# A change to a kernel

A Trainium2 kernel in Tile for eight cores. Each change is traced through the code before it is run; then its result is given, and at the end why.

## The inputs

From the reference program:

~~~python
D_MODEL = 1024
BATCH = 1
SEQ = 512
DEPTH = 2
HEAD_DIM = 64
N_HEADS_A = D_MODEL // (2 * HEAD_DIM)
N_HEADS_B = D_MODEL // (2 * HEAD_DIM)
N_KV_B = N_HEADS_B // 4
N_HEADS_C = D_MODEL // HEAD_DIM
WINDOW_B = 128
DILATION_PAIRS = ((128, 1), (512, 4), (2048, 16))
BLOCK = 128
D_FF = 4 * D_MODEL
EPS = 1e-6
EVEN_IN_WIDTH = 3 * N_HEADS_A * HEAD_DIM + N_HEADS_B * HEAD_DIM + 2 * N_KV_B * HEAD_DIM
EVEN_MIX_WIDTH = (N_HEADS_A + N_HEADS_B) * HEAD_DIM
ODD_IN_WIDTH = 3 * N_HEADS_C * HEAD_DIM + N_HEADS_C
ODD_MIX_WIDTH = N_HEADS_C * HEAD_DIM
kernel_name = "hybrid_dilated_swa_sink_fox_sqrelu"
_drawn_inputs = setup_float32
def setup_float32(seed: int = 0) -> dict:
    key = jax.random.key(0)
    ks = jax.random.split(key, 18)
    n_even = (DEPTH + 1) // 2
    n_odd = DEPTH // 2
    d = D_MODEL
    def nrm(k, shape, fan_in):
        return jax.random.normal(k, shape, jnp.float32) * fan_in ** -0.5
    def gain(k, shape):
        return 1.0 + 0.02 * jax.random.normal(k, shape, jnp.float32)
    return {
        "x": jax.random.normal(ks[0], (BATCH, SEQ, d), jnp.float32),
        "g_mix": gain(ks[1], (DEPTH, d)),
        "g_mlp": gain(ks[2], (DEPTH, d)),
        "w_in_even": nrm(ks[3], (n_even, d, EVEN_IN_WIDTH), d),
        "a_q_gain": gain(ks[4], (n_even, HEAD_DIM)),
        "a_k_gain": gain(ks[5], (n_even, HEAD_DIM)),
        "b_q_gain": gain(ks[6], (n_even, HEAD_DIM)),
        "b_k_gain": gain(ks[7], (n_even, HEAD_DIM)),
        "b_sinks": 0.5 * jax.random.normal(ks[8], (n_even, N_HEADS_B), jnp.float32),
        "w_out_even": nrm(ks[9], (n_even, EVEN_MIX_WIDTH, d), EVEN_MIX_WIDTH),
        "w_in_odd": nrm(ks[10], (n_odd, d, ODD_IN_WIDTH), d),
        "b_forget": jax.random.uniform(ks[11], (n_odd, N_HEADS_C), jnp.float32, 2.0, 6.0),
        "c_q_gain": gain(ks[12], (n_odd, HEAD_DIM)),
        "c_k_gain": gain(ks[13], (n_odd, HEAD_DIM)),
        "w_out_odd": nrm(ks[14], (n_odd, ODD_MIX_WIDTH, d), ODD_MIX_WIDTH),
        "w_up": nrm(ks[15], (DEPTH, d, D_FF), d),
        "w_down": nrm(ks[16], (DEPTH, D_FF, d), D_FF),
    }
def setup_float32(seed=0):
    import zlib
    import numpy as np
    out = dict(_drawn_inputs(seed))
    spreads = {}
    factors = {'g_mix': 4.632,
     'a_q_gain': 8.0,
     'a_k_gain': 8.0,
     'b_q_gain': 8.0,
     'b_k_gain': 8.0,
     'c_q_gain': 8.0,
     'c_k_gain': 8.0,
     'b_sinks': 64.0}
    for name, (base, spread) in spreads.items():
        noise = np.random.default_rng([zlib.crc32(name.encode()), seed]).standard_normal(out[name].shape)
        drawn = base * np.exp(spread * noise) if base else spread * noise
        out[name] = __import__('jax').numpy.asarray(drawn.astype(out[name].dtype))
    for name, factor in factors.items():
        out[name] = (out[name] * factor).astype(out[name].dtype)
    return out
def setup_inputs():
    return {k: jnp.asarray(v).astype(jnp.bfloat16) for k, v in setup_float32(0).items()}
~~~

## The kernel

This version passes the check below.

~~~python
import math
import numpy as np
import ml_dtypes
from concourse import bass, mybir
ALL = ("core_a", "core_b", "hbm")
F32 = mybir.dt.float32
BF = mybir.dt.bfloat16
FP = mybir.dt.float16
FR = mybir.dt.float32r
ALU = mybir.AluOpType
AF = mybir.ActivationFunctionType
EPS = 1e-6
NEG = -1.0e30
BIG = 3.0e38
def input_shard_spec():
    return {
        "g_mlp": (None, ALL),
        "w_out_even": (None, None, ALL),
        "w_out_odd": (None, None, ALL),
        "w_up": (None, None, ALL),
        "w_down": (None, ALL, None),
    }
def _tables():
    p = np.arange(128)[:, None]
    ta = np.full((8, 128, 512), NEG, np.float32)
    tb = np.full((8, 128, 256), NEG, np.float32)
    da = 384 + p - np.arange(512)[None, :]
    db = 128 + p - np.arange(256)[None, :]
    mult = np.zeros(da.shape)
    mult += (da >= 0) & (da <= 128)
    mult += (da >= 0) & (da % 4 == 0) & (da <= 512)
    mult += (da >= 0) & (da % 16 == 0) & (da <= 2048)
    ok = mult > 0
    okb = (db >= 0) & (db < 128)
    slopes = 2.0 ** (-8.0 * np.arange(1, 17) / 16)
    for c in range(8):
        ta[c][ok] = (np.log(np.maximum(mult, 1)) - slopes[8 + c] * da)[ok]
        tb[c][okb] = (-slopes[c] * db)[okb]
    return ta, tb
def _consts():
    c = np.zeros((128, 896), np.float32)
    c[:, 0:128] = np.eye(128)
    c[0:64, 128:192] = 1.0
    c[64:128, 192:256] = 1.0
    q, k = np.arange(128)[:, None], np.arange(128)[None, :]
    c[:, 256:384] = np.where(k > q, NEG, 0.0)
    c[:, 384:512] = np.where(q <= k, 1.0, 0.0)
    c[:, 512:896] = 1.0
    return c.astype(ml_dtypes.bfloat16)
def kernel(tc, ins, outs):
    nc = tc.nc
    out = outs[0]
    ta_np, tb_np = _tables()
    ta_d = nc.inline_tensor(ta_np, name="tab_a")
    tb_d = nc.inline_tensor(tb_np, name="tab_b")
    cst_d = nc.inline_tensor(_consts(), name="cst")
    G = [list(range(8))]
    with tc.sbuf_pool(name="sb", bufs=1) as sb, tc.psum_pool(name="ps", bufs=1) as ps:
        def T(shape, dt, name):
            return sb.tile(shape, dt, name=name)
        def W(shape, dt, tag, bufs):
            return sb.tile(shape, dt, name=tag, tag=tag, bufs=bufs)
        def mm():
            return ps.tile([128, 512], F32, name="mm", tag="mm", bufs=3)
        def sc():
            return ps.tile([128, 512], F32, name="sc", tag="sc", bufs=3)
        def tp(dt=BF):
            return ps.tile([128, 8, 128], dt, name="sc", tag="sc", bufs=3)
        def sm():
            return ps.tile([128, 512], F32, name="sm", tag="sm", bufs=2)
        x = ins["x"][0]
        xt = W([128, 4, 1024], BF, "big", 1)
        cst = T([128, 896], BF, "cst")
        rows = T([16, 128], BF, "rows")
        nc.sync.dma_start(out=rows[0:8, :], in_=ins["g_mix"][0].rearrange("(a b) -> a b", a=8))
        nc.scalar.dma_start(out=cst[:, 0:256], in_=cst_d[:, 0:256])
        for t in range(2):
            nc.scalar.dma_start(out=xt[:, t, :], in_=x[t * 128:(t + 1) * 128, :])
        nc.scalar.preload_act_table_set("natural_log_exp_and_others")
        pid = nc.sync.partition_id()
        ident = cst[:, 0:128]
        bdones = cst[:, 128:256]
        maskneg = cst[:, 256:384]
        trione = cst[:, 384:896]
        w0 = W([128, 8, 384], BF, "win", 1)
        we = ins["w_in_even"][0].rearrange("(kt p) n -> p kt n", p=128)
        kv = nc.s_assert_within(pid >> 2, 0, 1, skip_runtime_bounds_check_because="the core index is below 8")
        def load_w0(*sl):
            for lo, off in sl:
                nc.sync.dma_start(out=w0[:, :, lo:lo + 64], in_=we[:, :, bass.ds(off, 64)])
        load_w0((0, pid * 64), (64, pid * 64 + 1536), (128, pid * 64 + 512), (192, kv * 64 + 2048))
        for t in range(2, 4):
            nc.sync.dma_start(out=xt[:, t, :], in_=x[t * 128:(t + 1) * 128, :])
        load_w0((256, pid * 64 + 1024), (320, kv * 64 + 2176))
        rows2 = T([16, 128], BF, "rows2")
        nc.gpsimd.dma_start(out=rows2[0:2, :], in_=ins["g_mlp"][:, :])
        for r, (a, b) in enumerate((("a_q_gain", "b_q_gain"), ("a_k_gain", "b_k_gain"))):
            nc.gpsimd.dma_start(out=rows2[3 + r:4 + r, 0:64], in_=ins[a][:, :])
            nc.gpsimd.dma_start(out=rows2[3 + r:4 + r, 64:128], in_=ins[b][:, :])
        for r, a in enumerate(("c_q_gain", "c_k_gain")):
            nc.gpsimd.dma_start(out=rows2[5 + r:6 + r, :].rearrange("a (o n) -> a o n", o=2), in_=ins[a][:, :].rearrange("a (o n) -> a o n", o=1).to_broadcast([1, 2, 64]))
        TA = T([128, 512], F32, "TA")
        TB = T([128, 256], F32, "TB")
        sinkr = T([128, 1], BF, "sinkr")
        nc.sync.dma_start(out=rows2[2:3, :], in_=ins["g_mix"][1:2, bass.ds(pid * 128, 128)])
        nc.sync.dma_start(out=sinkr[:], in_=ins["b_sinks"][:, bass.ds(pid, 1)].partition_broadcast(128).rearrange("p a b -> p (a b)"))
        nc.sync.dma_start(out=TA[:], in_=ta_d[bass.ds(pid, 1)].rearrange("a p k -> (a p) k"))
        nc.sync.dma_start(out=TB[:], in_=tb_d[bass.ds(pid, 1)].rearrange("a p k -> (a p) k"))
        xc = T([128, 4, 128], BF, "xc")
        nc.sync.dma_start(out=xc[:], in_=x[:, bass.ds(pid * 128, 128)].rearrange("(t p) d -> p t d", p=128))
        wo0 = T([128, 8, 128], BF, "wo0")
        woe = ins["w_out_even"][0]
        for i in range(2):
            nc.sync.dma_start(out=wo0[i * 64:(i + 1) * 64], in_=woe[i * 512:(i + 1) * 512, :].rearrange("(r p) n -> p r n", p=64))
        wu, wd = [], []
        def load_mlp(l):
            u = T([128, 8, 512], BF, "wu0") if l == 0 else W([128, 8, 512], BF, "big", 1)
            d = T([128, 4, 1024], BF, "wd0") if l == 0 else W([128, 4, 1024], BF, "big2", 1)
            wu.append(u)
            wd.append(d)
            us_, ds_ = ins["w_up"][l].rearrange("(kt p) n -> p kt n", p=128), ins["w_down"][l].rearrange("(kt p) n -> p kt n", p=128)
            nu, nd = (8, 1) if l == 0 else (2, 1)
            return [(u[:, i:i + nu, :], us_[:, i:i + nu, :]) for i in range(0, 8, nu)] + \
                [(d[:, i:i + nd, :], ds_[:, i:i + nd, :]) for i in range(0, 4, nd)]
        later = []
        def feed(ap):
            if later:
                dst, src = later.pop(0)
                nc.gpsimd.tensor_copy(dst[:, 0, 0:1], ap)
                nc.sync.dma_start(out=dst, in_=src)
        first = load_mlp(0)
        nc.sync.dma_start(out=first[0][0], in_=first[0][1])
        nc.sync.dma_start(out=cst[:, 256:896], in_=cst_d[:, 256:896])
        epsb = T([128, 1], F32, "epsb")
        nc.vector.memset(epsb[:], EPS)
        eps2b = T([128, 1], F32, "eps2b")
        nc.vector.memset(eps2b[:], EPS * EPS)
        eps8 = T([8, 128], BF, "eps8")
        nc.vector.memset(eps8[:], EPS * 64.0 / 1024.0)
        wz = T([128, 256], BF, "wz")
        nc.vector.memset(wz[:], 0.0)
        onesc = T([128, 1], BF, "onesc")
        nc.vector.memset(onesc[:], 1.0)
        ones8 = T([8, 128], F32, "ones8")
        nc.vector.memset(ones8[:], 1.0)
        NH, HT = 2, 256
        yall = [[T([128, 8, HT], FP, f"yall{l}{h}") for h in range(NH)] for l in range(2)]
        x1all = [[T([128, 8, HT], BF, f"x1all{l}{h}") for h in range(NH)] for l in range(2)]
        prt = [[T([128, 8, HT], BF, f"prt{l}{h}") for h in range(NH - l)] for l in range(2)]
        ss1 = [[T([8, HT], F32, f"ss1_{l}{h}") for h in range(NH)] for l in range(2)]
        x2all = [T([128, 8, HT], FP, f"x2all{h}") for h in range(NH)]
        ss2 = [T([8, HT], F32, f"ss2_{h}") for h in range(NH)]
        oall = T([128, 2, 8, 128], BF, "oall")
        prc = [T([128, 8, 128], BF, f"prc{c}") for c in range(2)]
        oac = [T([128, 8, 128], BF, f"oac{c}") for c in range(2)]
        shared = [t[:] for t in (*yall[0], *yall[1], *x1all[0], *x1all[1], *prt[0], *prt[1],
                                 *ss1[0], *ss1[1], *x2all, *ss2, oall, *prc, *oac)]
        with tc.collective(replica_groups=G, shared_outs=shared, sems=len(shared)) as cc:
            sems = iter(cc.sems)
            def bcast(dst, src, **kw):
                s = next(sems)
                inc = cc.remote_dma_broadcast_einops(dst[:], src[:], remote_sem=s, **kw)
                cc.wait_inc(s, inc, acquire=[dst[:]])
            wh = T([128, 8, 384], FP, "wh")
            wl = T([128, 8, 256], FP, "wl")
            gc = T([128, 16], F32, "gc")
            gsm = T([128, 3, 8], F32, "gsm")
            gt = T([128, 2, 8], F32, "gt")
            gq = T([128, 2], F32, "gq")
            nsink = T([128, 1], F32, "nsink")
            bdr = T([128, 128], FR, "bdr")
            ident16 = T([128, 128], FP, "ident16")
            xres = [T([128, HT], F32, f"xres{h}") for h in range(NH)]
            xg = [T([128, HT], F32, f"xg{h}") for h in range(NH)]
            def gains_first():
                gp = tp()
                nc.tensor.transpose(gp[:, 0, 0:8], rows[0:8, :], ident[0:8, 0:8])
                nc.vector.tensor_copy(gsm[:, 2, :], gp[:, 0, 0:8])
                nc.vector.tensor_scalar(gt[:, 0, :], gsm[:, 2, :], 2097153.0, None, ALU.mult)
                nc.vector.tensor_tensor(gt[:, 1, :], gt[:, 0, :], gsm[:, 2, :], ALU.subtract)
                nc.vector.tensor_tensor(gsm[:, 0, :], gt[:, 0, :], gt[:, 1, :], ALU.subtract)
                nc.vector.tensor_tensor(gsm[:, 1, :], gsm[:, 2, :], gsm[:, 0, :], ALU.subtract)
            def fold():
                for m in range(2):
                    for kt in range(8):
                        cs = slice(m * 128, m * 128 + 128)
                        nc.vector.tensor_scalar(wh[:, kt, cs], w0[:, kt, cs], gsm[:, 0, kt:kt + 1], None, ALU.mult)
                        if kt == 7:
                            nc.vector.tensor_scalar(wl[:, kt, cs], w0[:, kt, cs], gsm[:, 1, kt:kt + 1], None, ALU.mult)
                        elif kt >= 5:
                            nc.gpsimd.tensor_scalar(wl[:, kt, cs], w0[:, kt, cs], gsm[:, 1, kt:kt + 1], None, ALU.mult)
                        else:
                            nc.scalar.activation(wl[:, kt, cs], w0[:, kt, cs], AF.Copy, scale=gsm[:, 1, kt:kt + 1])
                for kt in range(8):
                    last = nc.vector.tensor_scalar(wh[:, kt, 256:384], w0[:, kt, 256:384], gsm[:, 2, kt:kt + 1], None, ALU.mult)
                return last
            def gains_rest():
                gp = tp()
                nc.tensor.transpose(gp[:, 0, 0:7], rows2[0:7, :], ident[0:7, 0:7])
                nc.vector.tensor_copy(gc[:, 8:15], gp[:, 0, 0:7])
                nc.vector.tensor_scalar(gq[:], gc[:, 11:15:2], 0.125, None, ALU.mult)
                nc.vector.tensor_scalar(nsink[:], sinkr[:], -1.0, None, ALU.mult)
            def residual(h):
                r = tp()
                for i in range(2):
                    nc.tensor.transpose(r[:, i, :], xc[:, 2 * h + i, :], ident)
                nc.vector.tensor_copy(xres[h][:], r[:, 0:2, :])
                nc.scalar.activation(xg[h][:], xres[h][:], AF.Copy, scale=gc[:, 8:9])
            qT = [T([128, 512], (F32, FP)[l], f"qT{l}") for l in range(2)]
            kT = [T([128, 512], (F32, FP)[l], f"kT{l}") for l in range(2)]
            V = [T([128, 4, 128], FP, f"V{l}") for l in range(2)]
            rst0 = [T([128, 2], F32, f"rst{h}") for h in range(NH)]
            e0 = [T([128, 2], BF, f"e0{h}") for h in range(NH)]
            ncum = T([128, 2, 512], F32, "ncum")
            lhi = T([128, 4, 2], BF, "lhi")
            llo = T([128, 4, 2], BF, "llo")
            xT0w = W([128, 4, 1024], BF, "big2", 1)
            xT0 = [xT0w[:, 2 * h:2 * h + 2, :].rearrange("p a (k t) -> p (a k) t", t=HT) for h in range(NH)]
            marks = {}
            def prep_t(h):
                for g in range(2):
                    p = tp()
                    for i in range(2):
                        for k in range(4):
                            nc.tensor.transpose(p[:, 2 * k + i, :], xt[:, 2 * h + i, (4 * g + k) * 128:(4 * g + k + 1) * 128], ident)
                        yield
                    dst = xT0[h][:, 4 * g:4 * g + 4, :]
                    src = p[:].rearrange("p (k i) t -> p k (i t)", k=4)
                    if g == 0 or h == 1:
                        nc.vector.tensor_copy(dst, src)
                    else:
                        nc.scalar.copy(dst, src)
            def prep_s(h):
                ssx = T([128, 2], F32, f"ssx{h}")
                for i in range(2):
                    t = 2 * h + i
                    junk = W([128, 8, HT], BF, "snd", 2)[:, 0:4, :].rearrange("p a b -> p (a b)")
                    if i == 1:
                        nc.scalar.activation(junk, xt[:, t, :], AF.Square, accum_out=ssx[:, i:i + 1])
                    else:
                        nc.vector.tensor_tensor_reduce(junk, xt[:, t, :], xt[:, t, :], 1.0, 0.0, ALU.mult, ALU.add, ssx[:, i:i + 1])
                nc.vector.tensor_scalar(e0[h][:], ssx[:], EPS / 16.0, 64.0 * EPS * EPS, ALU.mult, ALU.add)
                nc.scalar.activation(rst0[h][:], ssx[:], AF.Ln, bias=epsb[:], scale=1.0 / 1024)
                nc.scalar.activation(rst0[h][:], rst0[h][:], AF.Exp, scale=-0.5)
            def qkv(l, h, xT, w):
                nv = 128 if l == 0 else 130
                qk = [mm(), mm()]
                vv = mm()
                sq = W([128, 512], FR, "sq", 2)
                rs = W([128, 512], F32, "rs", 2)
                hs = slice(2 * h, 2 * h + 2)
                v3 = vv[:, 0:2 * nv].rearrange("p (i n) -> p i n", i=2)
                if l == 1:
                    sb8 = T([8, HT], BF, f"sb8{h}")
                    rv = T([128, 2], F32, f"rv{h}")
                    nc.gpsimd.tensor_copy(sb8[:], ss2[h][:])
                def proj(m):
                    n = 0
                    for pi, wp in enumerate(w):
                        for kt in range(8):
                            nc.tensor.matmul(qk[m][:, 0:HT], wp[:, kt, m * 128:(m + 1) * 128], xT[:, kt, :],
                                             start=kt == 0 and pi == 0, stop=kt == 7 and pi == len(w) - 1)
                            n += 1
                            if n % 4 == 0:
                                yield
                    nc.scalar.activation(sq[:, m * HT:(m + 1) * HT], qk[m][:, 0:HT], AF.Square)
                def vals():
                    for i in range(2):
                        for kt in range(8):
                            nc.tensor.matmul(vv[:, i * nv:(i + 1) * nv], xT[:, kt, i * 128:(i + 1) * 128], w[0][:, kt, 256:256 + nv], start=kt == 0, stop=kt == 7)
                        yield
                    if l == 0:
                        for i in range(2):
                            nc.vector.tensor_scalar(V[0][:, 2 * h + i, :], v3[:, i, :], rst0[h][:, i:i + 1], None, ALU.mult)
                def norm(m):
                    ms = sm()
                    cs = slice(m * HT, (m + 1) * HT)
                    nc.tensor.matmul(ms[:, 0:HT], bdr[:], sq[:, cs], start=True, stop=False)
                    if l == 0:
                        for i in range(2):
                            nc.tensor.matmul(ms[:, i * 128:(i + 1) * 128], e0[h][:, i:i + 1].to_broadcast([128, 128]), ident, start=False, stop=i == 1)
                    else:
                        nc.tensor.matmul(ms[:, 0:HT], eps8[:], sb8[:], start=False, stop=True)
                    nc.scalar.activation(rs[:, cs], ms[:, 0:HT], AF.Ln, bias=eps2b[:] if l == 1 else 0.0, scale=1.0 / 64)
                    marks[l, h, m] = nc.scalar.activation(rs[:, cs], rs[:, cs], AF.Exp, scale=-0.5)
                    if m == 0:
                        nc.vector.scalar_tensor_tensor(qT[l][:, h * HT:(h + 1) * HT], qk[0][:, 0:HT], gq[:, l:l + 1], rs[:, 0:HT], ALU.mult, ALU.mult)
                    else:
                        nc.vector.scalar_tensor_tensor(kT[l][:, h * HT:(h + 1) * HT], qk[1][:, 0:HT], gc[:, 12 + 2 * l:13 + 2 * l], rs[:, HT:512], ALU.mult, ALU.mult)
                def gate_rs():
                    rp = sm()
                    for i in range(2):
                        nc.tensor.matmul(rp[:, i:i + 1], ss2[h][:, i * 128:(i + 1) * 128], ones8[:, 0:1], start=True, stop=True)
                    nc.scalar.activation(rv[:], rp[:, 0:2], AF.Ln, bias=epsb[:], scale=1.0 / 1024)
                    nc.scalar.activation(rv[:], rv[:], AF.Exp, scale=-0.5)
                def gate_vals():
                    z = T([128, 2, 2], F32, f"z{h}")
                    for i in range(2):
                        nc.vector.scalar_tensor_tensor(z[:, i, :], v3[:, i, 128:130], rv[:, i:i + 1], bfr[:], ALU.mult, ALU.add)
                    az = T([128, 2, 2], F32, f"az{h}")
                    nc.scalar.activation(az[:], z[:], AF.Abs)
                    nc.scalar.activation(az[:], az[:], AF.Exp, scale=-1.0)
                    nc.scalar.activation(az[:], az[:], AF.Ln, bias=1.0)
                    lf = T([128, 2, 2], F32, f"lf{h}")
                    nc.vector.scalar_tensor_tensor(lf[:], z[:], 0.0, az[:], ALU.min, ALU.subtract)
                    nc.vector.tensor_copy(lhi[:, hs, :], lf[:])
                    nc.vector.tensor_tensor(llo[:, hs, :], lf[:], lhi[:, hs, :], ALU.subtract)
                    for i in range(2):
                        nc.vector.tensor_scalar(V[1][:, 2 * h + i, :], v3[:, i, 0:128], rv[:, i:i + 1], None, ALU.mult)
                def cumsum():
                    for hd in range(2):
                        cp = sc()
                        lo = h * HT
                        for j in range(2):
                            src = trione[:, 0:HT - j * 128]
                            for part in (lhi, llo):
                                nc.tensor.matmul(cp[:, j * 128:HT], part[:, 2 * h + j, hd:hd + 1].to_broadcast([128, 128]), src,
                                                 start=j == 0 and part is lhi, stop=j == 1 and part is llo)
                        if h == 0:
                            nc.scalar.mul(ncum[:, hd, 0:HT], cp[:, 0:HT], -1.0)
                        else:
                            nc.vector.tensor_scalar(ncum[:, hd, lo:lo + HT], cp[:, 0:HT], -1.0, ncum[:, hd, lo - 1:lo], ALU.mult, ALU.add)
                        yield
                if l == 0:
                    yield from proj(0)
                    yield from proj(1)
                    norm(0)
                    vg = vals()
                    next(vg)
                    yield
                    norm(1)
                    yield from vg
                else:
                    if h == 0:
                        gate_rs()
                    yield from vals()
                    if h == 1:
                        gate_rs()
                    gate_vals()
                    yield from proj(0)
                    pk = proj(1)
                    next(pk)
                    norm(0)
                    yield
                    yield from pk
                    yield from cumsum()
                    norm(1)
                    yield
            ybf = [[T([128, HT], FP, f"ybf{l}{h}") for h in range(NH)] for l in range(2)]
            def softmax(l, t, hd, n, s, bias, sink):
                nm = f"{l}{t}{hd}"
                S = W([128, 520], F32, "S", 3)
                neg = T([128, 1], F32, "neg" + nm)
                P = W([128, 520], FP, "P", 4)
                den = T([128, 1], F32, "den" + nm)
                if sink:
                    nc.gpsimd.tensor_copy(S[:, n:n + 1], nsink[:])
                nc.vector.tensor_tensor_reduce(S[:, 0:n], s[:, 0:n], bias, -1.0, nsink[:] if sink else BIG, ALU.add, ALU.min, neg[:])
                ne = n + (1 if sink else 0)
                nc.scalar.activation(P[:, 0:ne], S[:, 0:ne], AF.Exp, bias=neg[:], scale=-1.0, accum_out=den[:])
                nc.vector.reciprocal(den[:], den[:])
                nc.vector.tensor_scalar(P[:, 0:n], P[:, 0:n], den[:], None, ALU.mult)
                return P
            def attn(l, h):
                yp = sm()
                blocks = []
                for i in range(2):
                    t = 2 * h + i
                    ts = slice(t * 128, (t + 1) * 128)
                    for hd in range(2):
                        j0 = max(t - 1, 0) if (l == 0 and hd == 1) else 0
                        n = (t + 1 - j0) * 128
                        ph = slice(hd * 64, hd * 64 + 64)
                        s = sc()
                        nc.tensor.matmul(s[:, 0:n], qT[l][ph, ts], kT[l][ph, j0 * 128:(t + 1) * 128], start=True, stop=l == 0)
                        if l == 1:
                            nc.tensor.matmul(s[:, n - 128:n], ident, maskneg, start=False, stop=True)
                            bias = ncum[:, hd, 0:n]
                        elif hd == 0:
                            bias = TA[:, (3 - t) * 128:512]
                        else:
                            bias = TB[:, 256 - n:256]
                        P = softmax(l, t, hd, n, s, bias, l == 0 and hd == 1)
                        blocks.append((i, hd, j0, n // 128, P))
                        yield
                prev = None
                def pv():
                    i, hd, j0, nb, PT = prev
                    ph = slice(hd * 64, hd * 64 + 64)
                    for b in range(nb):
                        nc.tensor.matmul(yp[ph, i * 128:(i + 1) * 128], V[l][:, j0 + b, ph], PT[:, b, :], start=b == 0, stop=b == nb - 1)
                for bi, (i, hd, j0, nb, P) in enumerate(blocks):
                    PT = W([128, 4, 128], FP, "PT", 4)
                    p = tp(FP)
                    for b in range(nb):
                        nc.tensor.transpose(p[:, b, :], P[:, b * 128:(b + 1) * 128], ident16[:])
                    if bi % 2 == 0:
                        nc.vector.tensor_copy(PT[:, 0:nb, :], p[:, 0:nb, :])
                    else:
                        nc.scalar.copy(PT[:, 0:nb, :], p[:, 0:nb, :])
                    yield
                    if prev is not None:
                        pv()
                    prev = (i, hd, j0, nb, PT)
                yield
                pv()
                nc.vector.tensor_copy(ybf[l][h][:], yp[:, 0:HT])
                bcast(yall[l][h], ybf[l][h], repeat="R p f -> S p R f")
                yield
            x1 = [[T([128, HT], F32, f"x1_{l}{h}") for h in range(NH)] for l in range(2)]
            r2 = [[T([128, HT], F32, f"r2_{l}{h}") for h in range(NH)] for l in range(2)]
            def stats(src, dst, ny=2):
                s2 = W([128, HT], BF, "s2", 2)
                nc.scalar.activation(s2[:], src[:], AF.Square)
                for _ in range(ny):
                    yield
                sp = sm()
                nc.tensor.matmul(sp[0:1, 0:HT], onesc[:], s2[:], start=True, stop=True)
                sr = W([1, HT], F32, "sr", 2)
                nc.scalar.copy(sr[:], sp[0:1, 0:HT])
                bcast(dst, sr, repeat="R p f -> S (R p) f")
                yield
            def outproj(l, h):
                op = sc()
                for r in range(8):
                    nc.tensor.matmul(op[:, 0:HT], wo[l][:, r, :], yall[l][h][:, r, :], start=r == 0, stop=r == 7)
                pay = T([128, HT], BF, f"pay{l}{h}")
                nc.vector.scalar_tensor_tensor(pay[:], op[:, 0:HT], gc[:, 8 + l:9 + l], xg[h][:], ALU.mult, ALU.add)
                bcast(x1all[l][h], pay, repeat="R p f -> S p R f")
                nc.vector.tensor_tensor(x1[l][h][:], op[:, 0:HT], xres[h][:], ALU.add)
                yield from stats(x1[l][h], ss1[l][h], 4)
            def rstd2(l, h):
                sp = sm()
                nc.tensor.matmul(sp[:, 0:HT], ones8[:], ss1[l][h][:], start=True, stop=True)
                nc.scalar.activation(r2[l][h][:], sp[:, 0:HT], AF.Ln, bias=epsb[:], scale=1.0 / 1024)
                nc.scalar.activation(r2[l][h][:], r2[l][h][:], AF.Exp, scale=-1.0)
            def mlp_up(l, h, us):
                for mp in range(2):
                    u = mm()
                    for m in range(2):
                        for kt in range(8):
                            mi = 2 * mp + m
                            nc.tensor.matmul(u[:, m * HT:(m + 1) * HT], wu[l][:, kt, mi * 128:(mi + 1) * 128], x1all[l][h][:, kt, :], start=kt == 0, stop=kt == 7)
                            if kt % 4 == 3:
                                yield
                    ur = W([128, 512], FP, "ur", 2)
                    nc.scalar.activation(ur[:], u[:], AF.Relu)
                    nc.vector.tensor_tensor(us[:, 2 * mp:2 * mp + 2, :].rearrange("p a b -> p (a b)"), ur[:], ur[:], ALU.mult)
                    feed(ur[:, 0:1])
            def mlp(l, h):
                us = W([128, 4, HT], BF, "us", 2)
                yield from mlp_up(l, h, us)
                snd = W([128, 8, HT], BF, "snd", 2)
                for mp in range(4):
                    if mp == 2:
                        rstd2(l, h)
                    d = mm()
                    for m in range(2):
                        mi = 2 * mp + m
                        for kt in range(4):
                            nc.tensor.matmul(d[:, m * HT:(m + 1) * HT], wd[l][:, kt, mi * 128:(mi + 1) * 128], us[:, kt, :], start=kt == 0, stop=kt == 3)
                        yield
                    dst = snd[:, 2 * mp:2 * mp + 2, :].rearrange("p a b -> p (a b)")
                    if mp % 2 == 0:
                        nc.vector.tensor_copy(dst, d[:])
                    else:
                        nc.scalar.copy(dst, d[:])
                    if mp < 3:
                        feed(dst[:, 0:1])
                bcast(prt[l][h], snd, rearrange="R p S f -> S p R f")
            def mlp_last():
                us = W([128, 4, HT], BF, "us", 2)
                yield from mlp_up(1, 1, us)
                for c in range(2):
                    if c == 1:
                        rstd2(1, 1)
                    snd = W([128, 8, HT], BF, "snd", 2)
                    for q in range(2):
                        d = mm()
                        for m in range(4):
                            mi = 4 * q + m
                            for kt in range(4):
                                nc.tensor.matmul(d[:, m * 128:(m + 1) * 128], wd[1][:, kt, mi * 128:(mi + 1) * 128], us[:, kt, c * 128:(c + 1) * 128], start=kt == 0, stop=kt == 3)
                            if m % 2:
                                yield
                        dst = snd[:, 2 * q:2 * q + 2, :].rearrange("p a b -> p (a b)")
                        nc.vector.tensor_copy(dst[:, 0:256], d[:, 0:256])
                        nc.scalar.copy(dst[:, 256:512], d[:, 256:512])
                    bcast(prc[c], snd[:, 0:4, :].rearrange("p a (b f) -> p (a b) f", f=128), rearrange="R p S f -> S p R f")
            def fin_last(c):
                sp = sm()
                for r in range(8):
                    nc.tensor.matmul(sp[:, 0:128], ident, prc[c][:, r, :], start=r == 0, stop=r == 7)
                cs = slice(c * 128, (c + 1) * 128)
                tmp = W([128, HT], F32, "tmp", 2)
                nc.vector.tensor_tensor(tmp[:, 0:128], sp[:, 0:128], r2[1][1][:, cs], ALU.mult)
                ob = T([128, 128], BF, f"obc{c}")
                nc.vector.tensor_tensor(ob[:], tmp[:, 0:128], x1[1][1][:, cs], ALU.add)
                yield
                p = tp()
                nc.tensor.transpose(p[:, 0, :], ob[:], ident)
                ot = T([128, 128], BF, f"otc{c}")
                nc.vector.tensor_copy(ot[:], p[:, 0, :])
                bcast(oac[c], ot, repeat="R p f -> S p R f")
                nc.sync.dma_start(out=out[0, HT + c * 128:HT + (c + 1) * 128, :], in_=oac[c][:].rearrange("p r f -> p (r f)"))
                yield
            def fin(l, h):
                if l == 0:
                    x1g = W([128, HT], F32, "x1g", 1)
                    nc.scalar.activation(x1g[:], x1[0][h][:], AF.Copy, scale=gc[:, 10:11])
                    r2g = W([128, HT], F32, "r2g", 1)
                    nc.scalar.activation(r2g[:], r2[0][h][:], AF.Copy, scale=gc[:, 10:11])
                sp = sm()
                for r in range(8):
                    nc.tensor.matmul(sp[:, 0:HT], ident, prt[l][h][:, r, :], start=r == 0, stop=r == 7)
                tmp = W([128, HT], F32, "tmp", 2)
                if l == 0:
                    nc.vector.tensor_tensor(tmp[:], sp[:, 0:HT], r2g[:], ALU.mult)
                    pay = T([128, HT], FP, f"pay2{h}")
                    nc.vector.tensor_tensor(pay[:], tmp[:], x1g[:], ALU.add)
                    bcast(x2all[h], pay, repeat="R p f -> S p R f")
                    tmp2 = W([128, HT], F32, "tmp", 2)
                    nc.vector.tensor_tensor(tmp2[:], sp[:, 0:HT], r2[0][h][:], ALU.mult)
                    nc.vector.tensor_tensor(xres[h][:], tmp2[:], x1[0][h][:], ALU.add)
                    nc.scalar.activation(xg[h][:], xres[h][:], AF.Copy, scale=gc[:, 9:10])
                    yield from stats(xres[h], ss2[h], 5)
                    return
                nc.vector.tensor_tensor(tmp[:], sp[:, 0:HT], r2[l][h][:], ALU.mult)
                ob = T([128, HT], BF, f"ob{h}")
                nc.vector.tensor_tensor(ob[:], tmp[:], x1[1][h][:], ALU.add)
                yield
                yield
                p = tp()
                for i in range(2):
                    nc.tensor.transpose(p[:, i, :], ob[:, i * 128:(i + 1) * 128], ident)
                ot = T([128, 2, 128], BF, f"ot{h}")
                nc.vector.tensor_copy(ot[:], p[:, 0:2, :])
                bcast(oall, ot, repeat="R p t f -> S p t R f")
                nc.sync.dma_start(out=out[0, h * HT:(h + 1) * HT, :].rearrange("(t p) d -> p t d", p=128),
                                  in_=oall[:].rearrange("p t r f -> p t (r f)"))
            w1 = W([128, 8, 386], BF, "win", 1)
            wodd = ins["w_in_odd"][0].rearrange("(kt p) n -> p kt n", p=128)
            bfr = T([128, 2], BF, "bfr")
            wo1 = T([128, 8, 128], BF, "wo1")
            wo = [wo0, wo1]
            def run(g, n=10 ** 6):
                for _ in range(n):
                    if next(g, True):
                        return
            def weave(main, bg, n=1):
                for _ in main:
                    run(bg, n)
            def chain(*gs):
                for g in gs:
                    yield from g
            def each(f, *a):
                f(*a)
                yield
            def warm(n, pool=sm):
                p = pool()
                for _ in range(n):
                    nc.tensor.matmul(p[:, 0:256], wz[:, 0:128], wz[:], start=True, stop=True)
            with tc.manual_schedule(engines={mybir.EngineType.PE}):
                warm(8)
                gains_first()
                prep_s(0)
                warm(4)
                run(prep_t(0))
                nc.vector.tensor_copy(bdr[:], bdones)
                nc.vector.tensor_copy(ident16[:], ident)
                fold()
                for s in range(3):
                    nc.sync.dma_start(out=w1[:, :, s * 128:(s + 1) * 128], in_=wodd[:, :, bass.ds(pid * 128 + s * 1024, 128)])
                nc.sync.dma_start(out=w1[:, :, 384:386], in_=wodd[:, :, bass.ds(pid * 2 + 3072, 2)])
                last = nc.sync.dma_start(out=bfr[:], in_=ins["b_forget"][:, bass.ds(pid * 2, 2)].partition_broadcast(128).rearrange("p a b -> p (a b)"))
                g = qkv(0, 0, xT0[0], [wh, wl])
                run(g, 4)
                run(prep_t(1))
                run(g, 4)
                gains_rest()
                run(g)
                with tc.issue_after(marks[0, 0, 1].ins):
                    prep_s(1)
                residual(0)
                bg = qkv(0, 1, xT0[1], [wh, wl])
                run(bg, 2)
                a0 = attn(0, 0)
                run(a0, 3)
                run(bg, 1)
                run(a0, 1)
                run(bg, 1)
                run(a0, 1)
                run(bg, 1)
                run(a0, 2)
                run(bg, 1)
                run(a0, 1)
                run(bg, 1)
                run(a0)
                for dst, src in first[1:]:
                    nc.gpsimd.tensor_copy(dst[:, 0, 0:1], ybf[0][0][:, 0:1])
                    nc.sync.dma_start(out=dst, in_=src)
                run(bg)
                woo = ins["w_out_odd"][0].rearrange("(kt p) n -> p kt n", p=128)
                later.extend([(wo1[:, i:i + 4, :], woo[:, i:i + 4, :]) for i in (0, 4)] + load_mlp(1))
                a1 = attn(0, 1)
                run(a1, 2)
                o0 = outproj(0, 0)
                run(o0, 1)
                run(a1, 2)
                run(a1, 2)
                m0 = mlp(0, 0)
                run(a1, 2)
                run(m0, 1)
                run(a1)
                run(m0, 1)
                run(o0)
                residual(1)
                run(m0, 6)
                weave(outproj(0, 1), m0)
                run(m0)
                m1 = mlp(0, 1)
                run(m1, 8)
                weave(fin(0, 0), m1)
                run(m1)
                g = qkv(1, 0, x2all[0], [w1])
                run(g)
                f = fin(0, 1)
                run(f, 1)
                warm(2, mm)
                a0 = attn(1, 0)
                run(a0, 4)
                run(f)
                warm(3, mm)
                run(a0)
                bg = qkv(1, 1, x2all[1], [w1])
                run(bg, 6)
                o0 = outproj(1, 0)
                run(bg, 1)
                run(o0, 1)
                run(bg)
                a1 = attn(1, 1)
                warm(4, mm)
                run(a1, 4)
                m0 = mlp(1, 0)
                run(m0, 2)
                run(a1, 2)
                run(m0, 1)
                run(a1, 2)
                run(m0, 1)
                run(a1)
                run(o0)
                run(m0, 4)
                weave(outproj(1, 1), m0)
                run(m0)
                m1 = mlp_last()
                run(m1, 8)
                weave(fin(1, 0), m1)
                run(m1, 3)
                weave(chain(each(run, m1, 2), fin_last(0)), m1)
                run(m1)
                warm(12)
                run(fin_last(1))
~~~

## The check

Each version is built for the chip and then run in the instruction-level simulator with its race detector on. The run must end, and the outputs must be finite and agree with the reference within bounds. A version can fail by a data race, a semaphore race, a deadlock, NaN or inf, wrong values, a read of memory that it has not written, or a refusal by the build. The simulator fills memory that was never written with NaN and refuses most reads of bytes that still belong to an earlier tile. Tile gives a tile its slot at its first write; tiles of one tag take their slots in the order in which the code first writes them, while other ready work may be reordered; a deadlock over slots is found when the kernel is built.

## Change 1, to the kernel above

~~~diff
--- before.py
+++ after.py
@@ -298,18 +298,18 @@
                     for i in range(2):
                         nc.vector.scalar_tensor_tensor(z[:, i, :], v3[:, i, 128:130], rv[:, i:i + 1], bfr[:], ALU.mult, ALU.add)
                     az = T([128, 2, 2], F32, f"az{h}")
-                    nc.scalar.activation(az[:], z[:], AF.Abs)
-                    nc.scalar.activation(az[:], az[:], AF.Exp, scale=-1.0)
+                    nc.vector.scalar_tensor_tensor(az[:], z[:], -1.0, z[:], ALU.mult, ALU.min)
+                    nc.scalar.activation(az[:], az[:], AF.Exp)
                     nc.scalar.activation(az[:], az[:], AF.Ln, bias=1.0)
                     lf = T([128, 2, 2], F32, f"lf{h}")
+                    nc.vector.scalar_tensor_tensor(lhi[:, hs, :], z[:], 0.0, az[:], ALU.min, ALU.subtract)
                     nc.vector.scalar_tensor_tensor(lf[:], z[:], 0.0, az[:], ALU.min, ALU.subtract)
-                    nc.vector.tensor_copy(lhi[:, hs, :], lf[:])
                     nc.vector.tensor_tensor(llo[:, hs, :], lf[:], lhi[:, hs, :], ALU.subtract)
                     for i in range(2):
                         nc.vector.tensor_scalar(V[1][:, 2 * h + i, :], v3[:, i, 0:128], rv[:, i:i + 1], None, ALU.mult)
                 def cumsum():
                     for hd in range(2):
-                        cp = sc()
+                        cp = mm()
                         lo = h * HT
                         for j in range(2):
                             src = trione[:, 0:HT - j * 128]
@@ -331,21 +331,21 @@
                     norm(1)
                     yield from vg
                 else:
-                    if h == 0:
-                        gate_rs()
-                    yield from vals()
-                    if h == 1:
-                        gate_rs()
-                    gate_vals()
                     yield from proj(0)
                     pk = proj(1)
                     next(pk)
                     norm(0)
                     yield
                     yield from pk
+                    gate_rs()
+                    vg = vals()
+                    next(vg)
+                    yield
+                    norm(1)
+                    yield from vg
+                    gate_vals()
+                    yield
                     yield from cumsum()
-                    norm(1)
-                    yield
             ybf = [[T([128, HT], FP, f"ybf{l}{h}") for h in range(NH)] for l in range(2)]
             def softmax(l, t, hd, n, s, bias, sink):
                 nm = f"{l}{t}{hd}"
@@ -363,7 +363,7 @@
                 return P
             def attn(l, h):
                 yp = sm()
-                blocks = []
+                blocks, todo = [], []
                 for i in range(2):
                     t = 2 * h + i
                     ts = slice(t * 128, (t + 1) * 128)
@@ -380,9 +380,16 @@
                             bias = TA[:, (3 - t) * 128:512]
                         else:
                             bias = TB[:, 256 - n:256]
-                        P = softmax(l, t, hd, n, s, bias, l == 0 and hd == 1)
-                        blocks.append((i, hd, j0, n // 128, P))
+                        todo.append((i, hd, j0, n // 128, (l, t, hd, n, s, bias, l == 0 and hd == 1)))
+                        def soft():
+                            i_, hd_, j_, n_, args = todo.pop(0)
+                            blocks.append((i_, hd_, j_, n_, softmax(*args)))
+                        if l == 0 or len(blocks) + len(todo) == 4:
+                            while todo:
+                                soft()
                         yield
+                        if l == 1 and len(todo) == 3:
+                            soft()
                 prev = None
                 def pv():
                     i, hd, j0, nb, PT = prev
@@ -523,7 +530,7 @@
                     nc.vector.tensor_tensor(tmp2[:], sp[:, 0:HT], r2[0][h][:], ALU.mult)
                     nc.vector.tensor_tensor(xres[h][:], tmp2[:], x1[0][h][:], ALU.add)
                     nc.scalar.activation(xg[h][:], xres[h][:], AF.Copy, scale=gc[:, 9:10])
-                    yield from stats(xres[h], ss2[h], 5)
+                    yield from stats(xres[h], ss2[h], 4)
                     return
                 nc.vector.tensor_tensor(tmp[:], sp[:, 0:HT], r2[l][h][:], ALU.mult)
                 ob = T([128, HT], BF, f"ob{h}")
@@ -623,24 +630,29 @@
                 weave(fin(0, 0), m1)
                 run(m1)
                 g = qkv(1, 0, x2all[0], [w1])
-                run(g)
+                run(g, 7)
                 f = fin(0, 1)
                 run(f, 1)
+                a0 = attn(1, 0)
+                run(a0, 3)
+                run(g)
+                run(a0, 1)
+                run(f)
                 warm(2, mm)
-                a0 = attn(1, 0)
-                run(a0, 4)
-                run(f)
-                warm(3, mm)
+                for _ in range(4):
+                    run(a0, 1)
+                    warm(2, mm)
                 run(a0)
                 bg = qkv(1, 1, x2all[1], [w1])
-                run(bg, 6)
+                run(bg, 5)
                 o0 = outproj(1, 0)
-                run(bg, 1)
+                run(bg, 2)
                 run(o0, 1)
+                a1 = attn(1, 1)
+                warm(2, sc)
+                run(a1, 3)
                 run(bg)
-                a1 = attn(1, 1)
-                warm(4, mm)
-                run(a1, 4)
+                run(a1, 1)
                 m0 = mlp(1, 0)
                 run(m0, 2)
                 run(a1, 2)
~~~

### Trace

1. Diff, in order.
 - `gate_vals`: the `AF.Abs` and `scale=-1.0` pair becomes a VectorE `min(-z, z)` followed by a plain `Exp`; `lhi` comes from its own `scalar_tensor_tensor` instead of a copy of `lf`.
 - `cumsum`: `cp` moves from tag `sc` (3 banks) to tag `mm` (3 banks).
 - `qkv` for l=1: the projections go first, then `gate_rs`, `vals`, `norm(1)`, `gate_vals`, a new yield and `cumsum`.
 - `attn`: softmaxes are queued in `todo`; for l=1 they run late.
 - `fin`, l=0: `stats` takes 4 yields, not 5.
 - Main sequence: `attn(1,0)` and `attn(1,1)` start before their `cumsum`; the warm-ups move, one onto `sc`.

2. Gate arithmetic. `scalar_tensor_tensor(az[:], z[:], -1.0, z[:], ALU.mult, ALU.min)` gives min(-z, z) = -|z|, and `Exp` at default scale gives exp(-|z|), the same value as before. The `Ln` with bias 1.0 is kept.
 `lhi[:, hs, :]` is [128,2,2], matching `z` and `az`. It is min(z,0) - az rounded to bf16, which is what a copy of fp32 `lf` rounds to. `llo` reads `lf` and `lhi`, both written on the lines above.
 The new VectorE operands all lie in SBUF and start at partition 0, so the Trainium skill's page on VectorE, which warns of two SBUF inputs in different quadrants, finds no such pair here.

3. Yields of `qkv(1, h)`. `w=[w1]` makes each `proj` 8 matmuls with yields at n=4 and n=8. The trips are:
 - y1, y2: `proj(0)`.
 - y3: square of q, `next(pk)` (4 matmuls), `norm(0)`.
 - y4: the rest of `proj(1)`.
 - y5: square of k, `gate_rs`, `vals` i=0.
 - y6: `norm(1)`, `vals` i=1.
 - y7: `gate_vals`.
 - y8, y9: `cumsum` hd=0 and hd=1.
 Is `rv` ready for `gate_vals`? `gate_rs` runs before y5 for both h. Is `sq`'s k half ready at `norm(1)`? It is written when `proj(1)` ends, after y4. `V[1]`, `lhi` and `llo` are written by y7, ahead of `cumsum`.

4. Does `cp = mm()` run out of slots? First writes in the tag are now qk[0], qk[1], vv, cp0, cp1. cp0 needs qk[0]'s bank, whose last reader is the `qT` write in `norm(0)` (y3). cp1 needs qk[1]'s bank, last read by the `kT` write in `norm(1)` (y6). Both are traced before y8 and need no later TensorE instruction, so this closes.
 In the old order `norm(1)` came after `cumsum`; with `mm` that would have kept qk[1] alive, and the reordering removes it.

5. Layer 1, first half. `run(g, 7)` stops after `gate_vals`. `run(f, 1)` uses one `sm` bank for `fin`'s `sp` and stops at the first yield in `stats`, before its own `sp`.
 `run(a0, 3)` issues scores for (t=0, hd0), (t=0, hd1), (t=1, hd0), each in an `sc` bank, with no softmax: all three `sc` banks are held.
 Does any new `sc` tile come before one is freed? The rest of `g` is only `cumsum`, now on `mm`. The next resumption of `a0` meets `if l == 1 and len(todo) == 3: soft()` before the fourth `s = sc()`. That softmax's `tensor_tensor_reduce` frees bank 0; it needs `ncum[:, 0, 0:n]`, written by ScalarE from cp0, which matmuls issued earlier fill. TensorE therefore waits on work that can finish.

6. Is `ncum` read before written? At the time of the scores, `bias = ncum[:, hd, 0:n]` is only a view. The reads are emitted inside `softmax`, after `run(g)` has traced both `nc.scalar.mul(ncum...)` writes, so the dependency is recorded in the correct direction.

7. Do the closures pick up wrong values? `todo` stores a tuple with `t`, `hd`, `n`, `s`, `bias` fixed. `soft` pops from the front, so `blocks` keeps its order. At the fourth block blocks=1 and todo=3, the sum is 4, and the `while` drains all. After the yield todo is empty, so no extra pop occurs.
 For l=0 the drain happens at once in each trip, with todo=1, the former behaviour.
 Four `P` tiles fit the 4 buffers of tag `P`; the fourth `S` reuses the first one's slot after its `Exp`.

8. Tail of `a0`. `run(a0, 1)` reaches the fourth score yield. `run(f)` then does `sp = sm()`, `sr` and the broadcast into `ss2[1]`; `yp` is unwritten until `pv`, so both `sm` banks are available in turn.
 The four `run(a0, 1)` plus `warm(2, mm)` trips cover the four PT yields: `pv` for block 0 in trip 3, for block 1 in trip 4. The final `run(a0)` does blocks 2 and 3, the copy and the broadcast. Warm tiles are never read and are released after their own matmuls.

9. Second half. `run(bg, 5)` and `run(bg, 2)` reach y7, so `kT[1]` columns 256:512 exist. `run(o0, 1)` puts `op` on `sc`; its two VectorE readers are emitted at once. The order in `sc` is op, warm, s0, s1, s2: between them s1 and s2 wait for op's readers and the warm matmuls.
 `run(bg)` runs `cumsum` on qk[0]'s and qk[1]'s banks. Its h=1 write reads `ncum[:, hd, 255:256]`, written in the first half.
 `run(a1, 1)` softmaxes block 0, then takes its bank for block 3. The total is 4 resumptions, as `run(a1, 4)` had. The next `mm` tile, `u` of `mlp(1, 0)`, takes vv's bank, released by `gate_vals`.

10. PSUM flags. The Trainium skill's PSUM page says a start clears the written bits over the whole bank in the quadrants touched. `vals` i=1 starts after group i=0 has finished, in disjoint columns. `norm(1)` between them uses an `sm` bank. `cp` has one start, at j=0 over all 256 columns, and j=1 adds to 128:256.

11. `stats(..., 4)`. `weave(fin(0, 0), m1)` now advances `m1` five steps instead of six. `run(m1)` finishes the rest; `rstd2(0, 1)` merely moves behind `sp`. The order of the broadcasts x2all[1], ss2[1], yall[1][0] is as before, each with its own semaphore.

12. Weighing. The riskiest new access is the fourth score tile with three `sc` banks held. `if l == 1 and len(todo) == 3: soft()` closes it, together with `cp = mm()`, which keeps `cumsum` off the full tag. No fault was found in values, slots or ordering; the forecast is a pass.

Verdict before the run: it passes the check (chance of passing: 88 in 100).

### Result

The version passed the check.

## Why change 1 passed

A near version read memory that it had not written, or went out of bounds:

~~~text
concourse.bass_interp.WorkerFailure: Worker process crashed during simulation: 1 (exit code 1), 2 (exit code 1), 3 (exit code 1), 4 (exit code 1), 5 (exit code 1), 6 (exit code 1), 7 (exit code 1), 8 (exit code 1)
Worker 1 raised RuntimeError: Attempt to read data for sbuf tensor ncum_205 (id: 71) accessed memory that's uninitialized
(The other workers' errors are in this exception's `raised`, and on stderr.)
~~~

From that version to this one:

~~~diff
--- before.py
+++ after.py
@@ -364,5 +364,5 @@
             def attn(l, h):
                 yp = sm()
-                blocks = []
+                blocks, todo = [], []
                 for i in range(2):
                     t = 2 * h + i
@@ -381,7 +381,14 @@
                         else:
                             bias = TB[:, 256 - n:256]
-                        P = softmax(l, t, hd, n, s, bias, l == 0 and hd == 1)
-                        blocks.append((i, hd, j0, n // 128, P))
+                        todo.append((i, hd, j0, n // 128, (l, t, hd, n, s, bias, l == 0 and hd == 1)))
+                        def soft():
+                            i_, hd_, j_, n_, args = todo.pop(0)
+                            blocks.append((i_, hd_, j_, n_, softmax(*args)))
+                        if l == 0 or len(blocks) + len(todo) == 4:
+                            while todo:
+                                soft()
                         yield
+                        if l == 1 and len(todo) == 3:
+                            soft()
                 prev = None
                 def pv():
~~~

The weakest place is the read of `ncum` in layer 1. The main sequence calls `run(a0, 3)` while `g` is parked after `gate_vals`, so both `cumsum` trips, which write `ncum[:, hd, 0:HT]`, are traced only by the following `run(g)`.

The near version called `softmax(l, t, hd, n, s, bias, ...)` beside each score. Its `tensor_tensor_reduce` therefore read `bias = ncum[:, hd, 0:n]` before any writer had been traced. With no earlier write to depend on, the read met bytes never written. The message names `ncum_205` as "uninitialized"; it does not name the instruction, which is likely that reduce in block 0 of `attn(1, 0)`.

Here `todo.append(...)` stores only the view and the scores. For l=1 the first `soft()` runs on the fourth resumption, under `len(todo) == 3`, after `run(g)`. It also gives back a `sc` bank before the fourth score needs one. In the second half `run(bg)` stands between `run(a1, 3)` and `run(a1, 1)` in the same way.

The rule comes from the code and the message: a dependency runs from writes traced earlier, so a read traced ahead of its only writer waits for nothing.

On a chip. No chip run of this version is shown, and a pass in the simulator leaves that open.

The trace in hindsight. The forecast was right. Step 6 decided it: "The reads are emitted inside `softmax`, after `run(g)`", exactly what the near version lacked. Step 5 closed the other half: three `sc` banks held, one released by `soft()` before the fourth score. Step 12 ranked that bank above the `ncum` read; the near run failed at the read. Recounted and holding: nine yields in `qkv` for l=1 with `gate_vals` before the seventh, five weave trips for `fin(0, 0)` instead of six, and `a1` resumed 3 + 1 = 4 times. The last aside of step 4 overstates: in the old order `vals` ran first, so `vv` was the first `mm` tile written, cp0 and cp1 would have taken the banks of `vv` and qk[0], and a live qk[1] would have blocked neither. The pass shows that the `mm` reuse of step 4 and the `sc` order of step 9 build and run without a deadlock.

To carry over. When a generator's consumer is started before the generator that fills a buffer has been run out, find the line where the read is actually emitted, not where its view is formed, and check that the buffer's writes are traced earlier. If reads are deferred, also count the banks held meanwhile and find the line that frees one before the next is needed.
